# A change to a kernel

A Trainium2 kernel in raw Bass for eight cores. Each change is traced through the code before it is run; then its result is given, and at the end why.

## The inputs

From the reference program:

~~~python
D_MODEL = 2048
BATCH = 8
SEQ = 2048
DEPTH = 1
HEAD_DIM = 64
N_Q_HEADS = D_MODEL // HEAD_DIM
N_KV_HEADS = 4
GQA_GROUP = N_Q_HEADS // N_KV_HEADS
WINDOW = 128
GLA_HEADS = 4
GLA_DK = (D_MODEL // 2) // GLA_HEADS
GLA_DV = D_MODEL // GLA_HEADS
GLA_GATE_RANK = 16
GLA_GATE_NORMALIZER = 16.0
GLA_CHUNK = 64
FFN_HIDDEN = ((8 * D_MODEL // 3 + 255) // 256) * 256
RMS_EPS = 1e-6
MASK_VALUE = -1e30
IN_WIDTHS = (
    N_Q_HEADS * HEAD_DIM,
    N_KV_HEADS * HEAD_DIM,
    N_KV_HEADS * HEAD_DIM,
    GLA_HEADS * GLA_DK,
    GLA_HEADS * GLA_DK,
    GLA_HEADS * GLA_DV,
    GLA_GATE_RANK,
    GLA_HEADS * GLA_DV,
    D_MODEL,
    D_MODEL,
)
D_IN = sum(IN_WIDTHS)
kernel_name = "hybrid_swa_sink_gla_swiglu_block"
def setup_inputs(seed: int = 0) -> dict:
    key = jax.random.key(seed)
    ks = jax.random.split(key, 14)
    f32 = jnp.float32
    def normal(k, shape, scale):
        return jax.random.normal(k, shape, f32) * scale
    return {
        "x": jax.random.normal(ks[0], (BATCH, SEQ, D_MODEL), f32),
        "norm1_w": 1.0 + normal(ks[1], (DEPTH, D_MODEL), 0.02),
        "w_in": normal(ks[2], (DEPTH, D_MODEL, D_IN), D_MODEL ** -0.5),
        "gla_gate_w2": normal(ks[3], (DEPTH, GLA_GATE_RANK, GLA_HEADS * GLA_DK), GLA_GATE_RANK ** -0.5),
        "gla_gate_b": normal(ks[4], (DEPTH, GLA_HEADS * GLA_DK), 0.02),
        "attn_sinks": normal(ks[5], (DEPTH, N_Q_HEADS), 0.5),
        "gla_norm_w": 1.0 + normal(ks[6], (DEPTH, GLA_DV), 0.02),
        "w_out": normal(ks[7], (DEPTH, D_MODEL, D_MODEL), D_MODEL ** -0.5),
        "norm2_w": 1.0 + normal(ks[8], (DEPTH, D_MODEL), 0.02),
        "w_ffn_gate": normal(ks[9], (DEPTH, D_MODEL, FFN_HIDDEN), D_MODEL ** -0.5),
        "w_ffn_up": normal(ks[10], (DEPTH, D_MODEL, FFN_HIDDEN), D_MODEL ** -0.5),
        "w_ffn_down": normal(ks[11], (DEPTH, FFN_HIDDEN, D_MODEL), FFN_HIDDEN ** -0.5),
        "final_norm_w": 1.0 + normal(ks[12], (D_MODEL,), 0.02),
    }
~~~

## The kernel

This version passes the check below. Parts that the changes do not touch are left out, as marked.

~~~python
import numpy as np
import concourse.bass as bass
import concourse.mybir as mybir
from collections import deque
from concourse.bass_utils import run_bass_kernel_spmd
F32 = mybir.dt.float32
BF16 = mybir.dt.bfloat16
AF = mybir.ActivationFunctionType
ALU = mybir.AluOpType
AX = mybir.AxisListType
D = 2048
T = 2048
HT = 1024
NTL = HT // 128
KC = D // 128
FF = 5632
HC = FF // 128
DIN = 12816
O_AQ, O_AK, O_AV, O_GQ, O_GK, O_GV, O_GLR, O_GR, O_GA, O_GB = (
    0, 2048, 2304, 2560, 3584, 4608, 6656, 6672, 8720, 10768)
EPS = 1e-6
NEG = -30000.0
KB = 1024
CELLS = 8
PIECES = (8, 8, 7, 7, 7, 7)
POFF = (0, 8, 16, 23, 30, 37)
LAST = len(PIECES) - 1
FIRST = ([((O_AV, 256), (O_GLR, 16)), KC * 272], [((O_AK, 256),), KC * 256], [((O_AQ, 512),), KC * 512],
         [((O_GA, 512),), KC * 512])
class Signal:
    def __init__(self, nc, name, values, step=1):
        self.sem = nc.alloc_semaphore(name=name)
        self.name = name
        self.step = step
        self.n = 0
        self.values = values.setdefault(name, {})
        self.final = values["final"]
    def up(self, key):
        self.n += self.step
        assert not self.final or self.values[key] == self.n, (self.name, key)
        self.values[key] = self.n
        return self.sem, self.step
    def at(self, key):
        return self.values[key] if self.final else self.values.get(key, self.step)
class Queue:
    def __init__(self, engine):
        self.e = engine
        self.seen = {}
    def wait_ge(self, sig, key):
        v = sig.at(key)
        if self.seen.get(sig.name, 0) < v:
            self.e.wait_ge(sig.sem, v)
            self.seen[sig.name] = v
def sb(nc, name, off, shape, dt):
    n = 1
    for s in shape:
        n *= s
    flat = nc.alloc_sbuf_tensor_at(name, [128, n], dt, offset=off)[:, :]
    if len(shape) == 1:
        return flat
    if len(shape) == 2:
        return flat.rearrange("p (a b) -> p a b", a=shape[0])
    return flat.rearrange("p (a b c) -> p a b c", a=shape[0], b=shape[1])
NBIG, NUP, NDN = 30, HC, 4 * len(PIECES)
NHALF = NBIG + NUP + NDN
NLOADS = 2 * NHALF
def cells_of(i):
    half, n = divmod(i, NHALF)
    ring = 4 - 4 * half
    if n < NBIG:
        c = 2 * ((n + 2 * half) % 4)
        return c, c + 1
    if n < NBIG + NUP:
        return ring + (n - NBIG) % 4,
    return (ring + n - NBIG - NUP) % CELLS,
def turned_by_dma(h, t):
    return h < 3 or t < 6
def banks_of(u):
    return (0, 1, 2, 3) if u % 2 == 0 else (4, 5, 6, 7)
def make_plan():
    plan = []
    put = plan.append
    pools = {"m": [0, 1, 2], "s": [3, 4, 5, 6, 7]}
    turn = {"m": 0, "s": 0}
    held = {b: () for b in range(8)}
    def bank(pool, *freed):
        lst = pools[pool]
        b = lst[turn[pool] % len(lst)]
        turn[pool] += 1
        return b, hold(b, *freed)
    def hold(b, *freed):
        before, held[b] = held[b], freed
        return before
# ... lines 94 to 96 left out
    def load():
        i = count["load"]
        if i == NLOADS or any(cell_busy[c] for c in cells_of(i)):
            return False
        put(("load", i, sum([cell_freed[c] for c in cells_of(i)], ())))
        for c in cells_of(i):
            cell_busy[c] = True
        count["load"] = i + 1
        return True
    def take():
        i = count["take"]
        count["take"] = i + 1
        return i
    def done_with(i, key):
        free_cells(cells_of(i), key)
    def free_cells(cells, key):
        for c in cells:
            cell_busy[c], cell_freed[c] = False, (key,)
        while load():
            pass
    chain_q, side_q, par = deque(), deque(), []
    def step(q):
        while q:
            try:
                next(q[0])
                return
            except StopIteration:
                q.popleft()
    def step_all():
        for gen in list(par):
            try:
                next(gen)
            except StopIteration:
                par.remove(gen)
    def tick():
        step(chain_q)
        step(side_q)
        step_all()
    def drain_par():
        while par:
            step_all()
    def drain(q):
        while q:
            for _ in q.popleft():
                pass
    def spaced(gen):
        for _ in gen:
            yield
            yield
    def sleep(n):
        for _ in range(n):
            yield
    def turned(norm, half, t, qs):
        for q in qs:
            b, prev = bank("s", ("d_nm", ("x", norm, half, t, q)))
            put(("turn", norm, half, t, q, b, prev))
    def norm1_tile(t):
        put(("n1_sq", 0, t))
        yield
        put(("n1_sc", 0, t))
        yield
        turned(1, 0, t, range(4))
        yield
    def norm1_next(t):
# ... lines 161 to 172 left out
        yield
    def norm1_col(t0):
        yield from sleep(8 * t0)
        for t in range(t0, NTL, 2):
            yield from norm1_next(t)
    def norm2_tile(half, t):
        put(("n2_sum", half, t))
        yield
        put(("n2_sc", half, t))
        yield
        turned(2, half, t, (0, 1))
        yield
        turned(2, half, t, (2, 3))
        yield
    def glr_tile(half, t):
        yield
        yield
        b, prev = bank("s", ("a_pj", ("glr", half, t)))
        put(("glr", half, t, b, prev))
        yield
    def w2_split():
        for i in range(5):
            put(("w2", i))
            yield
            if i == 0:
                yield
# ... lines 199 to 219 left out
        for dk in range(2):
# ... lines 221 to 227 left out
        for dk in range(2):
# ... lines 229 to 233 left out
    def gates_side(half, h):
        yield from gates_pre(half, h, 0)
        put(("gt_exp", half, h, 0))
        yield
        yield from gates_pre(half, h, 1)
    def chain_pair(half, h, t0):
        def c1(t):
            ba, pa = bank("s", ("d_ch", ("am", half, h, t)))
            bk, pk = (None, None) if turned_by_dma(h, t) else bank("s", ("a_ch", ("kt", half, h, t)))
            put(("c1", half, h, t, ba, pa, bk, pk))
        def c2(t):
            bo, po = bank("s", ("d_ch", ("G", half, h, t)))
            b0, p0 = bank("s", ("d_ch", ("S", half, h, t, 0)))
            b1, p1 = bank("s", ("d_ch", ("S", half, h, t, 1)))
            put(("c2", half, h, t, bo, po, (b0, b1), (p0, p1)))
            if turned_by_dma(h, t):
                put(("G_turn", half, h, t))
        def c3(t):
            b, p = (None, None) if turned_by_dma(h, t) else bank("s", ("d_ch", ("mT", half, h, t)))
            put(("c3", half, h, t, b, p))
        a, b_ = t0, t0 + 1
        c1(a)
        yield
        c2(a)
        yield
        c1(b_)
        yield
        c2(b_)
        yield
        c3(a)
        yield
        c3(b_)
        if t0 == NTL - 2 and half == 0 and h < 3:
            put(("s_save", h))
        yield
    def gla_head(half, h):
        i = take()
        for tb in range(2):
# ... lines 272 to 283 left out
        def settle():
            drain(chain_q)
            gate_bank[0] = "s"
            if h == 0 and half == 0:
                put(("v_prev",))
            if h + 1 < 4:
                side_q.append(gates_side(half, h + 1))
            put(("s_init", half, h))
            put(("k_turn", half, h))
        if h > 0:
            settle()
        iv, ir, ib = take(), take(), take()
        for p in range(4):
            if p > 0:
                chain_q.append(chain_pair(half, h, 2 * p - 2))
            for t in (2 * p, 2 * p + 1):
                b, prev = bank("m", ("a_gl", ("v", half, h, t)))
                put(("gv", half, h, t, iv, b, prev))
                if t == NTL - 1:
                    done_with(iv, ("p_pj", ("gv", half, h, t)))
# ... lines 304 to 316 left out
                    done_with(ib, ("p_pj", ("gb", half, h, t)))
                tick()
            drain(chain_q)
        drain(side_q)
        chain_q.append(chain_pair(half, h, NTL - 2))
    def out_projection(half):
        for i in range(6):
            put(("wo_x", half, i))
        for n in range(4 * NTL):
            g, t = divmod(n, NTL)
            if t == 0:
                i = take()
            if g == 0 and t == 6:
                drain(chain_q)
            b, prev = bank("m", ("d_wo", ("h", half, n)))
            put(("wo", half, n, i, b, prev))
            if t == NTL - 1:
                done_with(i, ("p_wo", (half, n)))
            if 2 <= n < 4 * NTL - 4:
                put(("wo_x", half, n + 4))
            put(("wo_add", half, n, b))
            tick()
            if g == 3:
                par.append(norm2_tile(half, t))
        put(("wo_st", half, 4 * NTL - 1))
        if half == 0:
            put(("s_save", 3))
# ... lines 344 to 348 left out
        def classic(sub, tb):
            n = 2 * tb + sub
            bg, pg = bank("m", ("a_ff", ("s", half, n)))
            put(("fg", half, n, sub, tb, ig, bg, pg))
            tick()
            bu, pu = bank("m", ("d_ff", (half, sub, tb)))
            put(("fu", half, n, sub, tb, iu, bu, pu))
            if (sub, tb) == (1, 1):
                done_with(ig, ("p_ff", ("g", half, n)))
                done_with(iu, ("p_ff", ("u", half, n)))
            tick()
# ... lines 360 to 387 left out
        up = u % 2
# ... lines 389 to 394 left out
        def product(m, b, first):
            put(("prod", half, u, m, i, b, done[b] if first else (), first))
            if m % 2:
                tick()
        def w_sum(name):
            if u + 1 < NUP:
                put(("w_sum", half, u + 1, name))
# ... lines 402 to 422 left out
    def final_first(t):
        put(("f_sum", 0, t))
        for g in range(4):
            put(("f_ld", t, g))
            yield
        yield from sleep(2)
        for g in range(4):
            put(("f_sc", t, g))
            yield
            put(("f_st", t, g))
        yield from sleep(3)
    def scale_last():
        for g in range(3):
            put(("t_pre", g))
            yield
    def tail_last(t):
        put(("f_sum", 1, t))
        put(("t_last", t))
        yield
    def tail_tile(t):
        put(("f_sum", 1, t))
        yield
        put(("t_tile", t))
        if t in (0, 1):
            yield
            put(("t_ld", t + 2))
# ... lines 449 to 495 left out
    def norm_step(t, n=1):
        if t < NTL:
            for _ in range(n):
                next(norm1[t])
# ... lines 500 to 504 left out
    for half in range(2):
# ... lines 506 to 523 left out
        for tb in range(2):
# ... lines 525 to 563 left out
def build_program(nc, values):
    def din(name, shape):
        return nc.dram_tensor(name, list(shape), F32, kind="ExternalInput").ap()
# ... lines 567 to 582 left out
    out = nc.dram_tensor("out", [T, D], F32, kind="ExternalOutput").ap()
    hd = nc.dram_tensor("hd", [T, D], F32, kind="Internal").ap()
    w2d = nc.dram_tensor("w2d", [96, 1024], BF16, kind="Internal").ap()
    sd = nc.dram_tensor("sd", [4, 128, 1024], F32, kind="Internal").ap()
# ... lines 587 to 593 left out
    def at(off, shape, dt):
        n = 4 if dt == F32 else 2
        for s in shape:
            n *= s
        assert off + n <= 212736, (off, shape)
        names[0] += 1
        return off, n, names[0], shape, dt
    def alloc(name, off, shape, dt):
        off, _, i, shape, dt = at(off, shape, dt)
        return sb(nc, "%s%d" % (name, i), base + off, shape, dt)
# ... lines 604 to 619 left out
    XO = C0 + 64 * KB
    X = alloc("X", XO, [KC, HT], BF16)
    MT = XO + 32 * KB
# ... lines 623 to 648 left out
    g_kt = [alloc("g_kt", M0 + (32 + 2 * j) * KB, [4, 256], BF16) for j in range(2)]
# ... lines 650 to 652 left out
    ki = alloc("ki", M0 + 44 * KB, [2, HT], BF16)
# ... lines 654 to 667 left out
    hsl = [alloc("hsl", W0 + 2 * KB * j, [512], F32) for j in range(4)]
# ... lines 669 to 674 left out
    xs = [dict([(n, alloc("xs", C0 + (32 * h + 8 + 8 * j) * KB, [8, 512], BF16)) for j, n in enumerate("ABC")],
               D=xq[0, 1], E=xq[1, 0]) for h in range(2)]
# ... lines 677 to 679 left out
    xnr = [alloc("xnr", W0 + 8 * KB + 4 * KB * j, [D], BF16) for j in range(2)]
# ... lines 681 to 684 left out
    ps = [nc.alloc_psum_tensor("ps%d" % i, [128, 512], F32) for i in range(3)]
    psS = nc.alloc_psum_tensor("psS", [128, 4, 512], F32)
    ps += [psS[:, i, :] for i in range(4)]
    ps.append(nc.alloc_psum_tensor("ps7", [128, 512], F32))
    sview = psS[:, :, :].rearrange("p b (c k) -> p (b c) k", c=2)
    def turned_view(b):
        return ps[b][:, 0:256].bitcast(BF16).rearrange("p (a b) -> p a b", a=4)
    def flat(ap):
        return ap.rearrange("p a b -> p (a b)")
    def col(j):
        return stat[:, j:j + 1]
    def norm_cols(norm, t):
        j = {1: 0, 2: 24, "f": 48, "g": 72}[norm] + 3 * t
        return col(j), col(j + 1), col(j + 2)
    def xbuf(half, t):
        return xn0[t] if half == 0 else xnr[t % 2]
    def hview(half, t, g):
        r0 = half * HT + t * 128
        return hd[r0:r0 + 128, g * 512:(g + 1) * 512]
    def oview(half, t, g):
        r0 = half * HT + t * 128
        return out[r0:r0 + 128, g * 512:(g + 1) * 512]
# ... lines 707 to 729 left out
    def weights(i):
        c = cells_of(i)
        return wsl[c[0] // 2] if len(c) == 2 else wcl[c[0]]
    def slot_cols(i, n):
        return weights(i)[:, 0:KC * n].rearrange("p (k c) -> p k c", k=KC)
    def w_quarter(i, r, c):
        return slot_cols(i, 256)[:, 8 * r:8 * r + 8, 128 * c:128 * c + 128]
    def w_extra(half, u, name):
        return wx[half][(3 * u + "ADE".index(name)) % 4]
    def ff_load(half, u):
        return half * NHALF + NBIG + u
    def sig(name, step=1):
        return Signal(nc, name, values, step)
    def dsig(name):
        return Signal(nc, name, values, 16)
    p_tr, p_pj, p_at, p_ch, p_wo, p_ff, p_dn = [sig(s) for s in (
        "p_tr", "p_pj", "p_at", "p_ch", "p_wo", "p_ff", "p_dn")]
    a_nm, a_pj, a_at, a_gt, a_gl, a_ch, a_wo, a_ff, a_dn, a_fin = [sig(s) for s in (
        "a_nm", "a_pj", "a_at", "a_gt", "a_gl", "a_ch", "a_wo", "a_ff", "a_dn", "a_fin")]
    d_c, d_nm, d_k, d_at, d_w2, d_gt, d_gl, d_ch, d_wo, d_ff, d_dn, d_fin, d_xs, d_ws = [sig(s) for s in (
        "d_c", "d_nm", "d_k", "d_at", "d_w2", "d_gt", "d_gl", "d_ch", "d_wo", "d_ff", "d_dn", "d_fin", "d_xs", "d_ws")]
# ... lines 751 to 761 left out
    x_G = [dsig("x_G%d" % i) for i in range(2)]
    x_n = [dsig("x_n%d" % i) for i in range(2)]
    l_S = [dsig("l_S%d" % i) for i in range(2)]
    s_S = [dsig("s_S%d" % i) for i in range(2)]
    l_h = [dsig("l_h%d" % i) for i in range(8)]
    s_h = [dsig("s_h%d" % i) for i in range(8)]
    l_t = [dsig("l_t%d" % i) for i in range(8)]
    s_t = [dsig("s_t%d" % i) for i in range(8)]
    s_y = [dsig("s_y%d" % i) for i in range(4)]
    signals = dict(d_nm=d_nm, a_pj=a_pj, d_at=d_at, d_gt=d_gt, a_gt=a_gt, d_ch=d_ch, a_ch=a_ch, d_gl=d_gl, a_gl=a_gl,
                   d_wo=d_wo, a_ff=a_ff, d_ff=d_ff, d_dn=d_dn, d_k=d_k, p_pj=p_pj, p_wo=p_wo, p_ff=p_ff, p_dn=p_dn)
    plan = make_plan()
    def tensor_program(pe):
        on = Queue(pe)
        def bank_free(prev):
            for s, key in prev:
                on.wait_ge(signals[s], key)
        def loaded(i):
            on.wait_ge(l_w[cells_of(i)[0]], (i, len(loads[i]) - 1))
        def group(o, lhs, rhs, n=KC):
            for k in range(n):
                ins = pe.matmul(o, lhsT=lhs(k), rhs=rhs(k), start=k == 0, stop=k == n - 1)
            return ins
        def turned4(tv, src, n=4):
            for j in range(n):
                ins = pe.transpose(out=tv[:, j, :], in_=src(j), identity=identb)
            return ins
        def feat(i, c0, tb, b, n=512):
            w = slot_cols(i, n)
            return group(ps[b][:, :], lambda k: w[:, k, c0:c0 + 128], lambda k: X[:, k, tb * 512:(tb + 1) * 512])
        def tok(i, n, t, b):
            w = slot_cols(i, n)
            return group(ps[b][:, 0:n], lambda k: X[:, k, t * 128:(t + 1) * 128], lambda k: w[:, k, 0:n])
        def x_block(norm, half, tb):
            for t in range(tb * 4, tb * 4 + 4):
                on.wait_ge(d_nm, ("x", norm, half, t, 3))
        for kind, *st in plan:
            if kind == "turn":
                norm, half, t, q, b, prev = st
                src = xbuf(half, t) if norm == 1 else hb[t]
                on.wait_ge(d_c, "cst")
                on.wait_ge(d_nm, ("sc", norm, half, t))
                bank_free(prev)
                turned4(turned_view(b), lambda j: src[:, (q * 4 + j) * 128:(q * 4 + j + 1) * 128]).then_inc(
                    *p_tr.up((norm, half, t, q)))
            elif kind == "v":
                half, t, i, b, prev = st
                loaded(i)
                on.wait_ge(d_nm, ("x", 1, half, NTL - 1 if half else t, 3))
                bank_free(prev)
                tok(i, 272, t, b).then_inc(*p_pj.up(("v", half, t)))
# ... lines 813 to 987 left out
    def scalar_program(act):
        on = Queue(act)
        on.wait_ge(d_c, "pconst")
        act.activation(out=ssb[:, 0:1], in_=pconst[:, 0:1], func=AF.Square).then_inc(*a_nm.up("table"))
        for kind, *st in plan:
            if kind == "n1_sq":
# ... lines 994 to 996 left out
                else:
                    on.wait_ge(l_xr[t % 2], t)
                    on.wait_ge(p_ff, ("M", 0, NUP - 1, 7))
                act.activation(out=X[:, :, t * 128:(t + 1) * 128],
                               in_=xbuf(half, t).rearrange("p (a b) -> p a b", a=KC), func=AF.Square,
                               accum_out=norm_cols(1, t)[0]).then_inc(*a_nm.up((half, t)))
            elif kind == "x_turn":
                t, q = st
                on.wait_ge(d_nm, ("sc", 1, 1, t))
                act.dma_start_transpose(out=X[:, q * 4:(q + 1) * 4, t * 128:(t + 1) * 128],
                                        in_=xnr[t % 2][:, q * 512:(q + 1) * 512]).then_inc(*x_n[t % 2].up((t, q)))
            elif kind == "v":
                half, t, i, b, prev = st
                on.wait_ge(p_pj, ("v", half, t))
                if t >= 4:
                    on.wait_ge(g_sp, (half, t - 4, 4))
                act.copy(out=gr[t % 4][:, 0, 0:16], in_=ps[b][:, 256:272]).then_inc(*a_pj.up(("z", half, t)))
# ... lines 1014 to 1061 left out
            elif kind == "gt_mm":
                half, h, tb, dk, b, prev = st
                on.wait_ge(d_gt, ("m", half, h, tb, dk))
                if (h, tb) > (0, 0):
                    on.wait_ge(d_gt, ("mid", half) + ((h, 0) if tb else (h - 1, 1)))
                    on.wait_ge(a_gt, ("c", half) + ((h, 0) if tb else (h - 1, 1)))
                act.activation(out=gl[:, dk, :], in_=ps[b][:, :], func=AF.Abs,
                               bias=gbias[:, h * 2 + dk:h * 2 + dk + 1]).then_inc(*a_gt.up(("l", half, h, tb, dk)))
            elif kind == "gt_log":
                half, h, tb = st
                on.wait_ge(a_gt, ("l", half, h, tb, 1))
                act.activation(out=flat(gl), in_=flat(gl), func=AF.Exp, scale=-1.0).then_inc(
                    *a_gt.up(("e", half, h, tb)))
# ... lines 1075 to 1124 left out
                    act.copy(out=g_ktok[t % 2], in_=flat(turned_view(bk)[:, 0:2, :])).then_inc(
                        *a_ch.up(("kt", half, h, t)))
            elif kind == "c2":
                half, h, t, bo, po, bu, pu = st
                on.wait_ge(p_ch, ("o", half, h, t))
                if t >= 2:
                    on.wait_ge(x_G[t % 2], (half, h, t - 2))
                elif t < 2 and h > 0:
                    on.wait_ge(x_G[t % 2], (half, h - 1, t + 6))
                act.activation(out=g_G[t % 2], in_=ps[bo][:, :], func=AF.Square,
                               accum_out=norm_cols("g", t % 4)[0]).then_inc(*a_ch.up(("sq", half, h, t)))
            elif kind == "wo_add":
                half, n, b = st
# ... lines 1138 to 1144 left out
            elif kind == "fg":
                half, n, sub, tb, i, b, prev = st
                on.wait_ge(p_ff, ("g", half, n))
                if n == 0:
                    for j in (5, 6):
                        on.wait_ge(s_h[j], ("x", half, 24 + j))
                elif n == 3:
                    on.wait_ge(d_ff, (half, 0, 0))
                act.activation(out=silu[n % 3], in_=ps[b][:, :], func=AF.Silu).then_inc(*a_ff.up(("s", half, n)))
            elif kind == "u_cp":
                half, u, m, b = st
                on.wait_ge(p_ff, ("M", half, u, m))
                if u == 2:
                    for j in (0, 1):
                        on.wait_ge(s_h[j], ("x", half, 24 + j))
                elif u == 3:
                    on.wait_ge(s_h[2], ("x", half, 26))
                if m == 1:
                    if u > 2:
# ... lines 1164 to 1187 left out
            elif kind == "dn_ev":
                half, g, t, b = st
                n = g * NTL + t
                dst = yX[:, t - 4, g * 512:(g + 1) * 512] if half == 1 and t >= 4 else hsl[n % 4]
                on.wait_ge(d_dn, (half, g, t))
                if n >= 3:
                    on.wait_ge(a_dn, (half, n - 1))
                act.activation(out=junk[t % 3], in_=dst, func=AF.Square,
                               accum_out=ssb[:, 32 + t * 4 + g:32 + t * 4 + g + 1]).then_inc(*a_dn.up((half, n)))
            elif kind == "t_last":
                t, = st
                r = norm_cols("f", t)[2]
                on.wait_ge(g_rs_, ("f", 1, t))
                for g in (0, 1):
                    if g == 0:
                        on.wait_ge(g_fin, 2)
                    y = yX[:, 3, g * 512:(g + 1) * 512]
                    act.activation(out=y, in_=y, func=AF.Copy, scale=r).then_inc(*a_fin.up(g))
    def vector_program(dve):
        on = Queue(dve)
        tt, stt, ts = dve.tensor_tensor, dve.scalar_tensor_tensor, dve.tensor_scalar
        def out_rows(half, hc):
            if half == 1 and hc >= 36:
                for j in range(4):
                    on.wait_ge(s_f[j], NTL - 1)
        for kind, *st in plan:
# ... lines 1214 to 1235 left out
            elif kind == "turn":
# ... lines 1237 to 1240 left out
                tt(out=X[:, q * 4:(q + 1) * 4, t * 128:(t + 1) * 128], in0=turned_view(b), in1=w,
                   op=ALU.mult).then_inc(*d_nm.up(("x", norm, half, t, q)))
            elif kind == "k":
                half, tb, kp, i, b, prev = st
# ... lines 1245 to 1332 left out
            elif kind == "gt_mm":
                half, h, tb, dk, b, prev = st
                on.wait_ge(p_ch, ("gt", half, h, tb, dk))
                on.wait_ge(l_c[4], 0)
                if (h, tb) > (0, 0):
                    on.wait_ge(a_gt, ("c", half) + ((h, 0) if tb else (h - 1, 1)))
                ts(out=gm[:, dk, :], in0=ps[b][:, :], scalar1=gbias[:, h * 2 + dk:h * 2 + dk + 1], scalar2=0.0,
                   op0=ALU.add, op1=ALU.min).then_inc(*d_gt.up(("m", half, h, tb, dk)))
            elif kind == "gt_sub":
                half, h, tb = st
                on.wait_ge(a_gt, ("n", half, h, tb))
                on.wait_ge(d_gt, ("m", half, h, tb, 1))
                tt(out=flat(gm), in0=flat(gm), in1=flat(gl), op=ALU.subtract).then_inc(*d_gt.up(("s", half, h, tb)))
# ... lines 1346 to 1364 left out
            elif kind == "gk":
                half, h, tb, dk, i, b, prev = st
                on.wait_ge(p_pj, ("gk", half, h, tb, dk))
                on.wait_ge(a_gt, ("i", half, h, tb))
                tt(out=ki[:, dk, tb * 512:(tb + 1) * 512], in0=ps[b][:, :], in1=ei[:, dk, :], op=ALU.mult).then_inc(
                    *d_gl.up(("k", half, h, tb, dk)))
            elif kind == "gr":
# ... lines 1372 to 1388 left out
            elif kind == "c2":
                half, h, t, bo, po, bu, pu = st
                on.wait_ge(a_gt, ("c", half, h, t // 4))
                for dk in range(2):
                    S = Sst[h % 2][:, dk, :]
# ... lines 1394 to 1403 left out
            elif kind == "c3":
                half, h, t, b, prev = st
                mv = mT[:, h * 4:(h + 1) * 4, t * 128:(t + 1) * 128]
                if not turned_by_dma(h, t):
                    on.wait_ge(p_ch, ("G", half, h, t))
                    G = turned_view(b)
                else:
                    on.wait_ge(x_G[t % 2], (half, h, t))
                    G = g_GT[t % 2]
                tt(out=mv, in0=G, in1=mv, op=ALU.add).then_inc(*d_ch.up(("mT", half, h, t)))
            elif kind == "x_mul":
                t, = st
                xv = X[:, :, t * 128:(t + 1) * 128]
                on.wait_ge(x_n[t % 2], (t, 3))
                tt(out=xv, in0=xv, in1=nw[:, 0, :].unsqueeze(2).to_broadcast([128, KC, 128]), op=ALU.mult).then_inc(
                    *d_nm.up(("x", 1, 1, t, 3)))
            elif kind == "wo_add":
                half, n, b = st
                on.wait_ge(p_wo, (half, n))
                on.wait_ge(l_h[n % 8], ("x", half, n))
                tt(out=hw[n % 8], in0=ps[b][:, :], in1=hw[n % 8], op=ALU.add).then_inc(*d_wo.up(("h", half, n)))
            elif kind == "fu":
# ... lines 1426 to 1433 left out
            elif kind == "x_sum":
                half, name = st
                for t in range(4 if name == "C" else NTL):
                    on.wait_ge(d_nm, ("x", 2, half, t, 3))
                on.wait_ge(p_wo, (half, 4 * NTL - 1))
                if name == "E":
# ... lines 1440 to 1509 left out
                    tt(out=ffT[:, u - 1, 0:512], in0=z, in1=silu[3], op=ALU.mult).then_inc(*d_ff.up((half, u - 1, 0)))
            elif kind == "dn_ev":
                half, g, t, b = st
                n = g * NTL + t
                dst = yX[:, t - 4, g * 512:(g + 1) * 512] if half == 1 and t >= 4 else hsl[n % 4]
                on.wait_ge(p_dn, (half, g, t, LAST))
                on.wait_ge(l_h[n % 4], ("h", half, n))
                tt(out=dst, in0=ps[b][:, :], in1=hsl[n % 4], op=ALU.add).then_inc(*d_dn.up((half, g, t)))
            elif kind == "f_sum":
                half, t = st
                on.wait_ge(a_dn, (half, 3 * NTL + t))
                dve.tensor_reduce(out=norm_cols("f", t)[0], in_=ssb[:, 32 + t * 4:32 + t * 4 + 4], axis=AX.X,
                                  op=ALU.add).then_inc(*d_fin.up(("sum", half, t)))
# ... lines 1523 to 1529 left out
            elif kind == "t_tile":
# ... lines 1531 to 1533 left out
                for g in range(4):
                    if t >= 4:
                        on.wait_ge(d_dn, (1, g, t))
                        y = yX[:, t - 4, g * 512:(g + 1) * 512]
                    elif g == 3:
# ... lines 1539 to 1554 left out
    def gpsimd_program(pool):
        on = Queue(pool)
        tt, ts, copy = pool.tensor_tensor, pool.tensor_scalar, pool.tensor_copy
        def rstd(cols, n, f, key):
            ss, mean, r = cols
            ts(out=mean, in0=ss, scalar1=f / n, scalar2=f * EPS, op0=ALU.mult, op1=ALU.add).then_inc(
                *g_rs_.up(("mean",) + key))
            on.wait_ge(d_c, "pconst")
            on.wait_ge(g_rs_, ("mean",) + key)
            tt(out=r, in0=mean, in1=pconst[:, 0:1], op=ALU.pow).then_inc(*g_rs_.up(key))
        for kind, *st in plan:
            if kind == "x_load":
# ... lines 1567 to 1570 left out
                else:
                    if t < 2:
                        on.wait_ge(d_ff, (0, NUP - 2, 0))
                    else:
                        on.wait_ge(x_n[t % 2], (t - 2, 3))
                    pool.dma_start(out=xnr[t % 2], in_=x[r0:r0 + 128, :]).then_inc(*l_xr[t % 2].up(t))
            elif kind == "load":
                i, prev = st
# ... lines 1579 to 1592 left out
            elif kind == "n2_sum":
                half, t = st
                on.wait_ge(d_nm, ("sum", 2, half, t))
                rstd(norm_cols(2, t), D, 1.0, (2, half, t))
            elif kind == "f_sum":
# ... lines 1598 to 1642 left out
            elif kind == "at_sum":
                half, i = st
                P = a_P[i % 3]
# ... lines 1646 to 1681 left out
            elif kind == "u_y":
                half, u = st
                if u == 2:
                    for j in (3, 4):
                        on.wait_ge(s_h[j], ("x", half, 24 + j))
                elif u > 3:
                    if u % 2:
# ... lines 1689 to 1694 left out
            elif kind == "t_pre":
                g, = st
                y = yX[:, 3, g * 512:(g + 1) * 512]
                on.wait_ge(d_dn, (1, g, 7))
                on.wait_ge(a_dn, (1, g * NTL + 7))
                on.wait_ge(l_fn, 1)
                tt(out=y, in0=y, in1=fnw_sb[:, g * 512:(g + 1) * 512], op=ALU.mult).then_inc(*g_fin.up(g))
    def sync_program(sp):
        on = Queue(sp)
        for kind, *st in plan:
            if kind == "init":
                sp.dma_start(out=nw[:, 0, :], in_=n1).then_inc(*l_c[0].up(0))
                sp.dma_start(out=cst_tmp, in_=cst).then_inc(*l_c[1].up(0))
                sp.dma_start(out=nw[:, 1, :], in_=n2).then_inc(*l_c[2].up(0))
                sp.dma_start(out=sink, in_=sink_l).then_inc(*l_c[3].up(0))
                sp.dma_start(out=gbias, in_=gb_d).then_inc(*l_c[4].up(0))
                sp.dma_start(out=w2m, in_=w2m_d).then_inc(*l_c[5].up(0))
            elif kind == "w2_load":
                on.wait_ge(s_w2, 0)
                on.wait_ge(x_n[0], (NTL - 2, 3))
                sp.dma_start(out=w2S[0:96, :], in_=w2d).then_inc(*l_w2.up("w2"))
            elif kind == "gnw":
                half, = st
                if half == 1:
                    on.wait_ge(a_dn, (0, 31))
                sp.dma_start(out=gnws, in_=gnw).then_inc(*l_gn.up(half))
            elif kind == "w2":
                i, = st
                if i == 0:
                    sp.dma_start(out=wt[0][0:96, :], in_=w2r).then_inc(*l_w2r.up(0))
                elif i == 4:
                    on.wait_ge(d_w2, "w2")
                    sp.dma_start(out=w2d, in_=w2S[0:96, :]).then_inc(*s_w2.up(0))
            elif kind == "at_turn":
                half, i = st
                on.wait_ge(g_at, (half, i))
                if i >= 2:
                    on.wait_ge(p_at, ("pv", half, i - 2))
                sp.dma_start_transpose(out=a_pc[i % 2], in_=flat(a_P[i % 3])).then_inc(*x_at[i % 2].up((half, i)))
            elif kind == "k_turn":
                half, h = st
                on.wait_ge(d_at, ("out", half, 31))
                for tb in range(2):
                    on.wait_ge(d_gl, ("k", half, h, tb, 1))
                    if h > 0:
                        on.wait_ge(p_ch, ("u", half, h - 1, tb * 4 + 3, 1))
                    for dk in range(2):
                        n = 4 if turned_by_dma(h, tb * 4 + 3) else 2
                        sp.dma_start_transpose(out=g_kt[tb][:, 0:n, dk * 128:(dk + 1) * 128],
                                               in_=ki[:, dk, tb * 512:tb * 512 + n * 128]).then_inc(
                            *x_kt[tb].up((half, h, dk)))
            elif kind == "G_turn":
                half, h, t = st
                on.wait_ge(d_ch, ("G", half, h, t))
                if t >= 2:
                    on.wait_ge(d_ch, ("mT", half, h, t - 2))
                elif h > 0:
                    on.wait_ge(d_ch, ("mT", half, h - 1, t + 6))
                sp.dma_start_transpose(out=g_GT[t % 2], in_=g_G[t % 2]).then_inc(*x_G[t % 2].up((half, h, t)))
            elif kind == "s_init":
                half, h = st
                if half == 1:
# ... lines 1757 to 1759 left out
                    else:
                        on.wait_ge(d_at, ("out", 1, 31))
                    sp.dma_start(out=flat(Sst[h % 2]), in_=sd[h]).then_inc(*l_S[h % 2].up(h))
            elif kind == "s_save":
                h, = st
                on.wait_ge(d_ch, ("S", 0, h, NTL - 1, 1))
                sp.dma_start(out=sd[h], in_=flat(Sst[h % 2])).then_inc(*s_S[h % 2].up(h))
            elif kind == "wo_x":
                half, n = st
                g, t = divmod(n, NTL)
                r0 = half * HT + t * 128
                if n >= 8:
                    on.wait_ge(s_h[n % 8], ("x", half, n - 8))
                    on.wait_ge(a_wo, ("h", half, n - 8))
                else:
                    on.wait_ge(a_gt, ("c", half, 3, 1))
                sp.dma_start(out=hw[n % 8], in_=x[r0:r0 + 128, g * 512:(g + 1) * 512]).then_inc(
                    *l_h[n % 8].up(("x", half, n)))
            elif kind in ("wo_add", "wo_st"):
                half, n = st[0], st[1] - (kind == "wo_add")
                if n >= 0:
                    g, t = divmod(n, NTL)
                    on.wait_ge(d_wo, ("h", half, n))
                    sp.dma_start(out=hview(half, t, g), in_=hw[n % 8]).then_inc(*s_h[n % 8].up(("x", half, n)))
            elif kind == "dn_h":
                half, n = st
                g, t = divmod(n, NTL)
                on.wait_ge(s_h[n % 8], ("x", half, n))
                if n >= 4:
                    pg, pt = divmod(n - 4, NTL)
                    on.wait_ge(d_dn, (half, pg, pt))
                    if not (half == 1 and pt >= 4):
                        on.wait_ge(s_h[n % 4], ("d", half, n - 4))
                        on.wait_ge(a_dn, (half, n - 4))
                else:
                    on.wait_ge(s_h[n], ("x", half, 24 + n))
                    on.wait_ge(d_ff, (half, NUP - 2, 0))
                sp.dma_start(out=hsl[n % 4], in_=hview(half, t, g)).then_inc(*l_h[n % 4].up(("h", half, n)))
            elif kind == "dn_ev":
                half, g, t, b = st
                n = g * NTL + t
                if not (half == 1 and (t >= 4 or g == 3)):
                    on.wait_ge(d_dn, (half, g, t))
                    sp.dma_start(out=hview(half, t, g), in_=hsl[n % 4]).then_inc(*s_h[n % 4].up(("d", half, n)))
            elif kind == "fnw":
                j, = st
                if j == 0:
                    for t in range(NTL):
                        on.wait_ge(p_tr, (2, 1, t, 3))
                else:
                    on.wait_ge(d_ff, (1, NUP - 2, 0))
                sp.dma_start(out=(fnw_a, fnw_sb)[j], in_=fnw).then_inc(*l_fn.up(j))
            elif kind == "f_ld":
                t, g = st
                on.wait_ge(s_h[(g * NTL + t) % 4], ("d", 0, g * NTL + t))
                if t > 0:
                    on.wait_ge(s_f[g], t - 1)
                sp.dma_start(out=fsl[g], in_=hview(0, t, g)).then_inc(*l_f[g].up(t))
            elif kind == "f_st":
                t, g = st
                on.wait_ge(d_fin, (0, t, g))
                sp.dma_start(out=oview(0, t, g), in_=fsl[g]).then_inc(*s_f[g].up(t))
            elif kind == "t_ld":
                t, = st
                for g in range(3):
                    q = (3 * t + g) % 8
                    on.wait_ge(p_dn, (1, 2, NTL - 1, LAST))
                    on.wait_ge(s_h[(g * NTL + t) % 4], ("d", 1, g * NTL + t))
                    if 3 * t + g >= 8:
                        on.wait_ge(s_t[q], divmod(3 * t + g - 8, 3))
                    sp.dma_start(out=tail[q], in_=hview(1, t, g)).then_inc(*l_t[q].up((t, g)))
            elif kind == "t_tile":
                t, = st
                for g in range(4):
                    on.wait_ge(d_fin, (1, t, g))
                    if t >= 4:
                        sp.dma_start(out=oview(1, t, g), in_=yX[:, t - 4, g * 512:(g + 1) * 512]).then_inc(
                            *s_y[t - 4].up(g))
                    elif g == 3:
                        sp.dma_start(out=oview(1, t, g), in_=hsl[t % 4]).then_inc(*s_h[t % 4].up(("d", 1, 24 + t)))
                    else:
                        q = (3 * t + g) % 8
                        sp.dma_start(out=oview(1, t, g), in_=tail[q]).then_inc(*s_t[q].up((t, g)))
            elif kind == "t_last":
                t, = st
                for g in (0, 3, 1, 2):
                    if g in (0, 1):
                        on.wait_ge(a_fin, g)
                    else:
                        on.wait_ge(d_fin, (1, t, g))
                    sp.dma_start(out=oview(1, t, g), in_=yX[:, t - 4, g * 512:(g + 1) * 512]).then_inc(
                        *s_y[t - 4].up(g))
        for j in range(4):
            on.wait_ge(s_f[j], NTL - 1)
            on.wait_ge(s_h[j], ("d", 1, 24 + j))
            on.wait_ge(s_y[j], 2 if j == 3 else 3)
        for q in range(8):
            on.wait_ge(s_t[q], (q // 3, q % 3) if q + 8 >= 12 else divmod(q + 8, 3))
    with nc.Block() as block:
        block.tensor(tensor_program)
# ... lines 1860 to 1863 left out
def build_nc():
    values = {"final": False}
    build_program(bass.Bass("TRN2", target_bir_lowering=False), values)
    values["final"] = True
    nc = bass.Bass("TRN2", target_bir_lowering=False)
    build_program(nc, values)
    return nc
def _consts():
    j = np.arange(128)[:, None]
    i = np.arange(128)[None, :]
    cst = np.zeros((128, 4, 128), np.float32)
    cst[:, 0, :] = np.eye(128, dtype=np.float32)
    cst[:, 1, :] = np.where(j <= i, 1.0, 0.0)
    cst[:, 2, :] = np.where(j > i, 1.0, 0.0)
    cst[:, 3, :] = np.where(i <= j, 1.0, 0.0)
    return cst
def _w2m():
    m = np.zeros((128, 4), np.float32)
    for blk, piece in enumerate((0, 1, 2, 0, 1, 0)):
        m[blk * 16:(blk + 1) * 16, piece] = 1.0
    return m
def _col_layout(v):
    return np.ascontiguousarray(np.asarray(v, np.float32).reshape(KC, 128).T)
def _run(w, cols):
    b = np.concatenate([w[:, c:c + n] for c, n in cols], axis=1).reshape(KC, 128, -1)
    return np.ascontiguousarray(b.transpose(1, 0, 2).reshape(128, -1))
def make_in_maps(inputs, ncores=8):
# ... lines 1891 to 1896 left out
    shared = {
# ... lines 1898 to 1908 left out
        "w2r": np.ascontiguousarray(np.tile(f(inputs["gla_gate_w2"])[0], (6, 1))),
# ... lines 1910 to 1919 left out
def kernel(**inputs):
    nc = build_nc()
    in_maps = make_in_maps(inputs, 8)
    res = run_bass_kernel_spmd(nc, in_maps, core_ids=list(range(8)))
    return np.stack([np.asarray(r["out"], dtype=np.float32) for r in res.results], axis=0)
~~~

## The check

Each version is built for the chip and then run in the instruction-level simulator with its race detector on. The run must end, and the outputs must be finite and agree with the reference within bounds. A version can fail by a data race, a semaphore race, a deadlock, NaN or inf, wrong values, a read of memory that it has not written, or a refusal by the build. The simulator fills memory that was never written with NaN and refuses most reads of bytes that still belong to an earlier tile.

## Change 1, to the kernel above

~~~diff
--- before.py
+++ after.py
@@ -74,7 +74,7 @@
         return ring + (n - NBIG) % 4,
     return (ring + n - NBIG - NUP) % CELLS,
 def turned_by_dma(h, t):
-    return h < 3 or t < 6
+    return h < 3 or t < 4
 def banks_of(u):
     return (0, 1, 2, 3) if u % 2 == 0 else (4, 5, 6, 7)
 def make_plan():
@@ -253,13 +253,22 @@
             put(("c3", half, h, t, b, p))
         a, b_ = t0, t0 + 1
         c1(a)
-        yield
+        if t0 > 0:
+            c3(a - 2)
+        yield
+        if t0 > 0:
+            c3(a - 1)
         c2(a)
         yield
         c1(b_)
         yield
         c2(b_)
         yield
+        if t0 < NTL - 2:
+            return
+        if h < 3:
+            yield
+            yield
         c3(a)
         yield
         c3(b_)
@@ -294,6 +303,9 @@
             settle()
         iv, ir, ib = take(), take(), take()
         for p in range(4):
+            if h == 3 and p == 2:
+                for n in range(6):
+                    put(("wo_x", half, n))
             if p > 0:
                 chain_q.append(chain_pair(half, h, 2 * p - 2))
             for t in (2 * p, 2 * p + 1):
@@ -320,8 +332,6 @@
         drain(side_q)
         chain_q.append(chain_pair(half, h, NTL - 2))
     def out_projection(half):
-        for i in range(6):
-            put(("wo_x", half, i))
         for n in range(4 * NTL):
             g, t = divmod(n, NTL)
             if t == 0:
@@ -1000,11 +1010,6 @@
                 act.activation(out=X[:, :, t * 128:(t + 1) * 128],
                                in_=xbuf(half, t).rearrange("p (a b) -> p a b", a=KC), func=AF.Square,
                                accum_out=norm_cols(1, t)[0]).then_inc(*a_nm.up((half, t)))
-            elif kind == "x_turn":
-                t, q = st
-                on.wait_ge(d_nm, ("sc", 1, 1, t))
-                act.dma_start_transpose(out=X[:, q * 4:(q + 1) * 4, t * 128:(t + 1) * 128],
-                                        in_=xnr[t % 2][:, q * 512:(q + 1) * 512]).then_inc(*x_n[t % 2].up((t, q)))
             elif kind == "v":
                 half, t, i, b, prev = st
                 on.wait_ge(p_pj, ("v", half, t))
@@ -1128,7 +1133,8 @@
                 half, h, t, bo, po, bu, pu = st
                 on.wait_ge(p_ch, ("o", half, h, t))
                 if t >= 2:
-                    on.wait_ge(x_G[t % 2], (half, h, t - 2))
+                    if turned_by_dma(h, t - 2):
+                        on.wait_ge(x_G[t % 2], (half, h, t - 2))
                 elif t < 2 and h > 0:
                     on.wait_ge(x_G[t % 2], (half, h - 1, t + 6))
                 act.activation(out=g_G[t % 2], in_=ps[bo][:, :], func=AF.Square,
@@ -1194,6 +1200,23 @@
                     on.wait_ge(a_dn, (half, n - 1))
                 act.activation(out=junk[t % 3], in_=dst, func=AF.Square,
                                accum_out=ssb[:, 32 + t * 4 + g:32 + t * 4 + g + 1]).then_inc(*a_dn.up((half, n)))
+                if not (half == 1 and (t >= 4 or g == 3)):
+                    on.wait_ge(d_dn, (half, g, t))
+                    act.dma_start(out=hview(half, t, g), in_=hsl[n % 4]).then_inc(*s_h[n % 4].up(("d", half, n)))
+            elif kind == "dn_h":
+                half, n = st
+                g, t = divmod(n, NTL)
+                on.wait_ge(s_h[n % 8], ("x", half, n))
+                if n >= 4:
+                    pg, pt = divmod(n - 4, NTL)
+                    on.wait_ge(d_dn, (half, pg, pt))
+                    if not (half == 1 and pt >= 4):
+                        on.wait_ge(s_h[n % 4], ("d", half, n - 4))
+                        on.wait_ge(a_dn, (half, n - 4))
+                else:
+                    on.wait_ge(s_h[n], ("x", half, 24 + n))
+                    on.wait_ge(d_ff, (half, NUP - 2, 0))
+                act.dma_start(out=hsl[n % 4], in_=hview(half, t, g)).then_inc(*l_h[n % 4].up(("h", half, n)))
             elif kind == "t_last":
                 t, = st
                 r = norm_cols("f", t)[2]
@@ -1731,17 +1754,21 @@
                 if i >= 2:
                     on.wait_ge(p_at, ("pv", half, i - 2))
                 sp.dma_start_transpose(out=a_pc[i % 2], in_=flat(a_P[i % 3])).then_inc(*x_at[i % 2].up((half, i)))
+            elif kind == "x_turn":
+                t, q = st
+                on.wait_ge(d_nm, ("sc", 1, 1, t))
+                sp.dma_start_transpose(out=X[:, q * 4:(q + 1) * 4, t * 128:(t + 1) * 128],
+                                       in_=xnr[t % 2][:, q * 512:(q + 1) * 512]).then_inc(*x_n[t % 2].up((t, q)))
             elif kind == "k_turn":
                 half, h = st
                 on.wait_ge(d_at, ("out", half, 31))
-                for tb in range(2):
+                for tb in range(2 if turned_by_dma(h, NTL - 1) else 1):
                     on.wait_ge(d_gl, ("k", half, h, tb, 1))
                     if h > 0:
                         on.wait_ge(p_ch, ("u", half, h - 1, tb * 4 + 3, 1))
                     for dk in range(2):
-                        n = 4 if turned_by_dma(h, tb * 4 + 3) else 2
-                        sp.dma_start_transpose(out=g_kt[tb][:, 0:n, dk * 128:(dk + 1) * 128],
-                                               in_=ki[:, dk, tb * 512:tb * 512 + n * 128]).then_inc(
+                        sp.dma_start_transpose(out=g_kt[tb][:, :, dk * 128:(dk + 1) * 128],
+                                               in_=ki[:, dk, tb * 512:(tb + 1) * 512]).then_inc(
                             *x_kt[tb].up((half, h, dk)))
             elif kind == "G_turn":
                 half, h, t = st
@@ -1781,26 +1808,6 @@
                     g, t = divmod(n, NTL)
                     on.wait_ge(d_wo, ("h", half, n))
                     sp.dma_start(out=hview(half, t, g), in_=hw[n % 8]).then_inc(*s_h[n % 8].up(("x", half, n)))
-            elif kind == "dn_h":
-                half, n = st
-                g, t = divmod(n, NTL)
-                on.wait_ge(s_h[n % 8], ("x", half, n))
-                if n >= 4:
-                    pg, pt = divmod(n - 4, NTL)
-                    on.wait_ge(d_dn, (half, pg, pt))
-                    if not (half == 1 and pt >= 4):
-                        on.wait_ge(s_h[n % 4], ("d", half, n - 4))
-                        on.wait_ge(a_dn, (half, n - 4))
-                else:
-                    on.wait_ge(s_h[n], ("x", half, 24 + n))
-                    on.wait_ge(d_ff, (half, NUP - 2, 0))
-                sp.dma_start(out=hsl[n % 4], in_=hview(half, t, g)).then_inc(*l_h[n % 4].up(("h", half, n)))
-            elif kind == "dn_ev":
-                half, g, t, b = st
-                n = g * NTL + t
-                if not (half == 1 and (t >= 4 or g == 3)):
-                    on.wait_ge(d_dn, (half, g, t))
-                    sp.dma_start(out=hview(half, t, g), in_=hsl[n % 4]).then_inc(*s_h[n % 4].up(("d", half, n)))
             elif kind == "fnw":
                 j, = st
                 if j == 0:
~~~

### Trace

1. The diff, hunk by hunk.
   - `turned_by_dma`: head 3, t = 4, 5 leave the DMA path, so PE turns t = 4..7 (`g_ktok`, `g_G`, extra "s" banks).
   - `chain_pair`: the `c3` entries of a pair move into the next pair; only the pair at t0 = 6 emits its own.
   - `gla_head` / `out_projection`: `wo_x` 0..5 (loads into `hw`, `l_h`) move to head 3, p = 2.
   - Scalar: loses `x_turn`. The `c2` wait on `x_G` becomes conditional. It gains the `dn_ev` store (`hsl` to `hd`, `s_h`) and `dn_h` (`hd` to `hsl`, `l_h`).
   - Sync: gains `x_turn` (`x_n`). `k_turn` skips tb = 1 for head 3. It loses `dn_h` and the `dn_ev` store.

2. Chain order, head 3.
   - Pair 0 emits c1(0), c2(0), c1(1), c2(1) and returns. Pair 2 emits c1(2), c3(0), c3(1), c2(2), c1(3), c2(3).
   - `G_turn` t = 2 waits for `("mT", half, h, t - 2)`, which is mT(0). c3(0) precedes c2(2), so the wait points backward in the plan.
   - Pair 6 runs during the output projection, one step per tick. At n = 0: c1(6), c3(4). At n = 1: c3(5), c2(6). At n = 2: c1(7). At n = 3: c2(7). At n = 4: c3(6). At n = 5: c3(7).
   - Does `wo` for tile 4 or 5 reach PE before the transposes that it needs? No: c3(4) and c3(5) are emitted at n = 0 and 1, before n = 4. Tiles 6 and 7 are covered at n = 4 and 5.

3. Is `g_G[0]` overwritten at t = 6 while PE still reads G(4)?
   - ACT first runs `on.wait_ge(p_ch, ("o", half, h, t))` with t = 6.
   - PE's entry order is c3(4), c3(5), c2(6), and the Trainium skill's TensorE page says that matmuls complete in program order. DVE's c3 wait shows that the turn of G signals `p_ch` as well. The larger count therefore covers the read of G(4), and the dropped `x_G` wait is not needed there.
   - For t = 4, t - 2 = 2 is still turned by DMA, so its wait stays.
   - `g_ktok[0]` at t = 6 follows c2(4) in PE's order. The ACT wait before that copy is in left-out lines.

4. `k_turn` for head 3 now raises only `x_kt[0]`. The PE waits on `x_kt` are in left-out lines. The output slice `[:, :, ...]` has 4 blocks of 128 and the source 512 columns, so the shapes agree.

5. `wo_x` moved earlier: n < 8 waits for `a_gt` `("c", half, 3, 1)`. The offset of `hw` is left out, so whether that wait covers every former user of those bytes cannot be read here.

6. `x_turn` on sync: every `x_n` increment still comes from one engine program. The wait on `("sc", 1, 1, t)` is kept. `w2_load` on the same queue waits for `x_n[0]` at (6, 3); the place where the plan puts it is left out.

7. The moved `dn_h` and `dn_ev` stores: the data waits travel with them (`s_h`, `d_dn`, `a_dn`, `d_ff`). What about the counts? `Signal.up` does `self.n += self.step` and records `self.values[key] = self.n` at the moment when the builder calls it. Each engine program is one function with its own `for kind, *st in plan`, so all the `up` calls of one engine happen in one run over the whole plan, before or after those of another engine.
   - Before the change, `l_h` and `s_h` were raised only in `sync_program`, so call order equalled plan order.
   - After it, `l_h[0..3]` and `s_h[0..3]` are raised in both `scalar_program` and `sync_program`. At run time their increments alternate by phase: x keys of half 0, h/d keys of half 0, x keys of half 1, and so on.

8. Numbers with scalar traced before sync, for `l_h[0]`.
   - `dn_h` raises it for n = 0, 4, ..., 28 in each half: 16 increments of 16, hence 256. In sync, `("x", 0, 0)` then gets 272.
   - At run time the first increment is the DMA of `wo_x` n = 0, which brings the semaphore to 16.
   - DVE's first `wo_add` does `on.wait_ge(l_h[n % 8], ("x", half, n))`, that is `l_h[0] >= 272`. The further increments need `dn_h`, on ACT, which follows the feed-forward of half 0, which needs this `wo_add`. `wo_x` n = 8 needs `s_h[0]` at `("x", 0, 0)`, whose store waits for `d_wo` from the same `wo_add`. Nothing can raise the semaphore, and all engines stop.

9. Numbers with sync traced first; the `block` calls after `block.tensor` are left out, so both orders need a check.
   - `l_h[0]`: x keys n = 0, 8, 16, 24 over two halves take 16..128, so the output projection of half 0 passes. `("h", 0, 0)` then gets 144.
   - At run time `l_h[0]` holds 4 × 16 = 64 after the x loads of half 0, and 80 after `dn_h` n = 0.
   - DVE's `dn_ev` n = 0 waits for `l_h[0] >= 144`. The next increment is `dn_h` n = 4, which waits for `d_dn` of n = 0, raised by that same `dn_ev`. This is a closed cycle at 80.
   - `s_h[0]` is mis-numbered in the same way: `("d", 0, 0)` gets 144 where 80 would arrive.

10. Do the two build passes repair or refuse this? `build_nc` traces both passes in the same order, so the assertion `self.values[key] == self.n` holds and the build ends with the wrong thresholds fixed. `Queue.seen` only drops waits that are already covered.

11. Weighing. The cycle in steps 8 and 9 is certain under either tracing order. The places in left-out lines (the home of `hw`, where `w2_load` is put, the `x_kt` waits) are only possible faults. The forecast is that the run stops with engines waiting for ever: on `l_h[0]` at the first `wo_add` of half 0, or, with sync traced first, at the first `dn_ev` of half 0.

Verdict before the run: it deadlocks (chance of passing: 3 in 100).

### Result

The version deadlocked.

~~~text
DeadlockException: Deadlock detected!
simulate(): machine quiescent with 5 timeline(s) still parked — deadlock:
  Core 0: ACT waits for DVE, DVE waits for ACT.
  Core 0: ACT is stuck at I-20023 (EventSemaphore, just before kernel.py:1147): d_wo (Sem125) is 0 and must be >= 1. DVE I-24284 (TensorTensor, kernel.py:1447) would add 1, but comes 1 instruction after I-24283, where DVE is stuck; 63 more instructions would add to it.
  Core 0: DVE is stuck at I-24283 (EventSemaphore, just before kernel.py:1447): l_h0 (Sem189) is 16 and must be >= 272. ACT I-20559 (DMACopy, kernel.py:1219) would add 16, but comes 536 instructions after I-20023, where ACT is stuck; 22 more instructions would add to it.
  Core 0: PL is stuck at I-29257 (EventSemaphore, just before kernel.py:1583): a_ch (Sem112) is 84 and must be >= 88. ACT I-20028 (Activation, kernel.py:1125) would add 1, but comes 5 instructions after I-20023, where ACT is stuck; 107 more instructions would add to it.
  Core 0: SP is stuck at I-30781 (EventSemaphore, just before kernel.py:1810): d_wo (Sem125) is 0 and must be >= 1. DVE I-24284 (TensorTensor, kernel.py:1447) would add 1, but comes 1 instruction after I-24283, where DVE is stuck; 63 more instructions would add to it.
  Core 0: PE is stuck at I-4661 (EventSemaphore, just before kernel.py:925): d_ch (Sem124) is 148 and must be >= 149. DVE I-24286 (TensorTensor, kernel.py:1410) would add 1, but comes 3 instructions after I-24283, where DVE is stuck; 171 more instructions would add to it.
~~~

## Trying a fix

Step 8 found this fault. DVE's `l_h0` threshold 272 is its 256 from ACT's 16 `dn_h` keys plus 16, while the semaphore holds 16. `d_wo` at 0 parks ACT and SP. Thresholds must follow run order, so the down-projection keys need separate semaphores on both lists.

~~~diff
--- before.py
+++ after.py
@@ -36,5 +36,10 @@
         self.values = values.setdefault(name, {})
         self.final = values["final"]
+    twin = None
+    def part(self, key):
+        return self.twin if self.twin and key[0] in ("h", "d") else self
     def up(self, key):
+        if self.part(key) is not self:
+            return self.part(key).up(key)
         self.n += self.step
         assert not self.final or self.values[key] == self.n, (self.name, key)
@@ -48,4 +53,5 @@
         self.seen = {}
     def wait_ge(self, sig, key):
+        sig = sig.part(key)
         v = sig.at(key)
         if self.seen.get(sig.name, 0) < v:
@@ -776,4 +782,7 @@
     l_h = [dsig("l_h%d" % i) for i in range(8)]
     s_h = [dsig("s_h%d" % i) for i in range(8)]
+    for i in range(4):
+        l_h[i].twin = dsig("l_d%d" % i)
+        s_h[i].twin = dsig("s_d%d" % i)
     l_t = [dsig("l_t%d" % i) for i in range(8)]
     s_t = [dsig("s_t%d" % i) for i in range(8)]
@@ -1216,4 +1225,6 @@
                 else:
                     on.wait_ge(s_h[n], ("x", half, 24 + n))
+                    if half == 1:
+                        on.wait_ge(s_h[n], ("d", 0, 28 + n))
                     on.wait_ge(d_ff, (half, NUP - 2, 0))
                 act.dma_start(out=hsl[n % 4], in_=hview(half, t, g)).then_inc(*l_h[n % 4].up(("h", half, n)))
~~~

Each part is raised in trace order; only `t_tile` on sync adds to ACT's d counts, and 272 shows that scalar is traced first. The added wait restores what the shared count gave half 1's first `dn_h`. Eight more semaphores should fit. The main risk is `dn_h` on ACT waiting for `d_ff` ahead of ACT work which that count needs, since its plan position is left out. A pass is somewhat more likely than not. Chance of passing: 60 in 100.

The patched version failed with a data race.

~~~text
RaceCondition: Single-core race (core 0)
WRITE(gl90_132) without proper synchronization with prior op READ(hsl126_168) that updates s_d2 to 128, but this WRITE only waited on s_d2 >= 112. The prior op is SDMA packets on HWDGE queue of Activation (qActDynamicHW) engines 0,1,2,3,4,5,6,7,8,9,10,11,12,13,14,15 (#62 on engine 0).
Prior Instruction I-20768 : ACT DMACopy out=[dt.float32@hd_set+1574400:[[2048, 128], [1, 512]]] in=[dt.float32@hsl126_168_set:[[512, 128], [1, 512]]] queue=qActDynamicHW mode=Copy oob_is_err=True cce_op=AluOpType.bypass single_packet=False ant_dge_precooked=True  update:S[s_d2]+=16
Current Instruction I-21123 : ACT Activation out=[dt.float32@gl90_132_set:[[1024, 128], [1, 512]]] in=[dt.float32@ps1_set:[[512, 128], [1, 512]], dt.float32@gbias5_47_set:[[8, 128], [1, 1]], 1, 0] func=ActivationFunctionType.Abs  update:S[a_gt]++1
~~~

### A second try, on top of the first

The first fault is gone: half 0 passes and another fault, which the deadlock hid, shows. `hsl126_168` is read by ACT's store of n = 30: eighth increment on `s_d2`, 8 × 16 = 128. ACT's `gt_mm` writes `gl90_132` over those bytes; ACT had waited only for 112, n = 26, in `dn_h` n = 30. The change moved that store from sync to ACT's queue. On sync, within a ring, a later transpose's write followed the store's read, so its semaphore likely covered it. This repair waits for the last four stores of half 0 before reuse. ACT's `gt_mm` is the fault's place; DVE's `gt_mm`, and sync at `gnw` for its later DMAs, may have lost the same order and get the wait too. All four slots are waited for, as other overlaps are left out.

~~~diff
--- before.py
+++ after.py
@@ -1077,4 +1077,7 @@
                 half, h, tb, dk, b, prev = st
                 on.wait_ge(d_gt, ("m", half, h, tb, dk))
+                if half == 1 and (h, tb) == (0, 0):
+                    for j in range(4):
+                        on.wait_ge(s_h[j], ("d", 0, 28 + j))
                 if (h, tb) > (0, 0):
                     on.wait_ge(d_gt, ("mid", half) + ((h, 0) if tb else (h - 1, 1)))
@@ -1369,4 +1372,7 @@
                 on.wait_ge(p_ch, ("gt", half, h, tb, dk))
                 on.wait_ge(l_c[4], 0)
+                if half == 1 and (h, tb) == (0, 0):
+                    for j in range(4):
+                        on.wait_ge(s_h[j], ("d", 0, 28 + j))
                 if (h, tb) > (0, 0):
                     on.wait_ge(a_gt, ("c", half) + ((h, 0) if tb else (h - 1, 1)))
@@ -1752,4 +1758,6 @@
                 if half == 1:
                     on.wait_ge(a_dn, (0, 31))
+                    for j in range(4):
+                        on.wait_ge(s_h[j], ("d", 0, 28 + j))
                 sp.dma_start(out=gnws, in_=gnw).then_inc(*l_gn.up(half))
             elif kind == "w2":
~~~

The stores n = 28 to 31 are issued in ACT's earlier `dn_ev` entries, so the waits close no cycle, and half 1's increments on these semaphores follow ACT's own wait in `gt_mm`. The reported write is then ordered. The risk is another reader or writer in left-out lines, on Pool or in half 1's tail, that relied on sync's ring order or on the shared counts. A pass is more likely than not. Chance of passing: 62 in 100.

The patched version passed the check.

The pass confirms separate counts plus the restored order together (the patched version was not run on a chip). It cures both faults and may order more than needed: only ACT's write after the n = 30 store was reported, and the waits on other slots, on DVE and on sync guess at left-out overlaps and were not tested alone. `s_d` still relies on scalar being traced before sync's `t_tile`.

## Why change 1 failed

The rule comes from the code: `Signal.up` does `self.n += self.step` when a program is traced, so a key's threshold follows tracing order, while the semaphore follows run order. In the passing kernel every printed increment of `l_h` and `s_h` was in `sync_program`, where both orders agree.

The second rule is that of one ring: a later packet's write comes after an earlier packet's read, so a wait on a later DMA of that ring can cover the read. Nothing gives this order between the rings of two issuing engines. Once the stores of `hsl` were on ACT's queue, sync's later transposes no longer covered them, and a write over those bytes needs another wait that covers the store's read, such as one on the store's own semaphore. That sync's transposes protected `gl` before the change is likely, since some lines are left out.

A chip would hang on the first fault as well (not run): the thresholds are in the program, and the Trainium skill's hang page lists unsatisfiable semaphore waits as a usual cause.

The trace in hindsight. The forecast of a deadlock was right, and steps 7 and 8 decided it. The message's "22 more" also fits 24 increments in all, one landed and one named.

Step 9 is false in one number: "`("d", 0, 0)` gets 144". SP also raises `s_h[0]` in `t_tile` for t = 0, g = 3, so eight x keys and that one make 144, and `("d", 0, 0)` would get 160. That order was not run; the result shows scalar traced first.

The trace missed the second fault. Step 7 says that "the data waits travel with them" and stops there: it does not ask what the stores' place on sync's queue had ordered. The deadlock hid this until the first try.

Steps 4, 5 and 6 rested on left-out lines, and step 3 leaned on unprinted PE lines. The patched version keeps those edits and passed, so they brought no fault that the check finds there.

To carry over. When a change moves increments of a keyed signal to another engine's program, check that each signal is still raised by one program only, or that tracing order still matches run order, since thresholds are numbered in tracing order. When it moves a DMA to another engine's queue, check also which later reuse of its buffers relied on the order within the old ring, and restore that order there, most simply with a wait on the DMA's own semaphore.
